# A change to a kernel

A Trainium2 kernel in raw Bass. Each change is traced through the code before it is run; then its result is given, and at the end why.

## The inputs

From the reference program:

~~~python
D_MODEL = 1024
BATCH = 1
SEQ = 256
DEPTH = 2
DEC_BATCH = 8
DEC_SEQ = 1
PAST_LEN = 2048
PAGE_SIZE = 128
A_HEADS = 6
A_NOPE = 64
A_ROPE = 32
A_VDIM = 64
Q_LORA = 256
KV_LORA = 128
ATTN_QBLOCK = 128
B_HEADS = 6
B_HDIM = 64
DIL_PATTERNS = ((128, 1), (512, 4), (2048, 16))
B_MAX_WINDOW = 2048
C_CH = 256
C_WIDTH = 31
A_WIDTH = A_HEADS * A_VDIM
B_WIDTH = B_HEADS * B_HDIM
MIX_WIDTH = A_WIDTH + B_WIDTH + C_CH
IN_COLS = Q_LORA + KV_LORA + A_ROPE + 3 * B_WIDTH + 2 * C_CH
PEER_HEADS = 8
N_KEYS = 128
N_EXPERTS = N_KEYS * N_KEYS
PEER_KDIM = 256
PEER_TOPK = 16
PEER_BLOCK = 128
ROPE_THETA = 10000.0
EPS = 1e-6
NEG_INF = -1e30
kernel_name = "hymba_mla_dilated_conformer_peer_step"
~~~

The reference program's inputs, by name, type and shape:

~~~text
x_prompt: float32 [1, 256, 1024]
x_sample: float32 [8, 1, 1024]
cache_kv_latent: float32 [2, 160, 128, 128]
cache_k_rope: float32 [2, 160, 128, 32]
state_win_k: float32 [2, 8, 2048, 6, 64]
state_win_v: float32 [2, 8, 2048, 6, 64]
state_conv: float32 [2, 8, 30, 256]
page_table: int32 [8, 16]
norm_mix: float32 [2, 1024]
w_in: float32 [2, 1024, 2080]
q_norm: float32 [2, 256]
w_uq: float32 [2, 256, 576]
kv_norm: float32 [2, 128]
w_ukv: float32 [2, 128, 768]
conv_w: float32 [2, 31, 256]
conv_b: float32 [2, 256]
conv_ln_g: float32 [2, 256]
conv_ln_b: float32 [2, 256]
w_out: float32 [2, 1024, 1024]
norm_ffn: float32 [2, 1024]
peer_wq: float32 [2, 1024, 2048]
peer_subkeys: float32 [2, 8, 2, 128, 128]
peer_u: float32 [2, 16384, 1024]
peer_v: float32 [2, 16384, 1024]
norm_final: float32 [1024]
~~~

## The kernel

This version passes the check below. Parts that the changes do not touch are left out, as marked.

~~~python
from contextlib import ExitStack
import numpy as np
import concourse.bass as bass
from concourse import mybir
F32 = mybir.dt.float32
F32R = mybir.dt.float32r
I32 = mybir.dt.int32
U32 = mybir.dt.uint32
ALU = mybir.AluOpType
ACT = mybir.ActivationFunctionType
AX = mybir.AxisListType.X
P = 128
D = 1024
KD = D // P
SEQ, NB = 256, 8
T = SEQ + NB
TOK = [(0, 128), (128, 128), (256, 8)]
DEPTH = 2
PAST, PAGE = 2048, 128
NPG = PAST // PAGE
NH = 6
HP = NH // 2
NOPE, ROPE, LAT = 64, 32, 128
HD = 64
QL = 256
CW, CC = 31, 256
CQ, CKV, KR, QB, KB, VB, GA, GB = 0, 256, 384, 416, 800, 1184, 1568, 1824
ZC = 2080
ZCH = [(0, 416), (416, 384), (800, 384), (1184, 384), (1568, 512)]
UQ = NH * (NOPE + ROPE)
SA, SB = float((NOPE + ROPE) ** -0.5), float(HD ** -0.5)
PH, NK, TOPK = 8, 128, 16
NSUB = 2 * PH
EPS = 1e-6
NEG = -1e30
DIL = (1, 4, 16)
UN = 4
JH = NK // 2
GG = 4
NGRP = SEQ // GG
EXP_TILE = (21, 49, 31)
SLOT_TILE = {0: 28, 1: 57}
PT_TILE, PR_TILE = 39, 41
PAST_STEP = (0, 1, 2, 3, 5, 6, 8, 9)
WINDOW_STEP = (8, 9, 10)
PART_STEP = 11
V_HALF = NK // UN // 2 + 1
HB_TILE, GZ_TILE, GY_TILE, STEP = 1, 6, 44, 4
XO = ((0, 1, 2), (2, 0, 1))
# ... lines 50 to 103 left out
JOBS = job_plan()
NUM = {name: n for n, (name, _) in enumerate(JOBS)}
LATE = {("slot", 0): 6, ("pT",): 7, ("pr",): 6, ("slot", 1): 7, ("hB", 0): 4, ("hB", 1): 5, ("gy",): 6}
BANK = [LATE.get(name, n % 8) for n, (name, _) in enumerate(JOBS)]
PRIOR = [max([m for m in range(n) if BANK[m] == BANK[n]], default=None) for n in range(len(JOBS))]
READ = {}
for _n, (_name, _who) in enumerate(JOBS):
    READ[_name] = (_who, sum(w == _who for _, w in JOBS[:_n + 1]))
def program(nc, A, C, outs):
    (y_p, y_s, lat_p, kr_p, wk_p, wv_p, cv_p, lat_s, kr_s, wk_s, wv_s, cv_s) = outs
    with ExitStack() as ctx:
        def sb(name, shape, dt=F32):
            return ctx.enter_context(nc.sbuf_tensor(name, shape, dt))
        layer_sems = []
        def sem(name):
            s = ctx.enter_context(nc.semaphore(name))
            layer_sems.append(s)
            return s
        now = [0]
        def pair(name):
            return [ctx.enter_context(nc.semaphore(f"{name}{i}")) for i in range(DEPTH)]
        X = sb("X", [P, 3, D])
        ident = sb("ident", [P, P])
        iota = sb("iota", [P, P])
# ... lines 128 to 149 left out
        BIG = SEQ * P
        TAIL = 968
        big = sb("big", [P, BIG + TAIL])
        O_HT, O_HP, O_SLOT = 8192, 8192 + KD * T, 8192 + KD * T + 4096
        with nc.sbuf_tensor("region", [P, O_SLOT + 3 * T], F32) as region:
            pass
        hT = region[:, O_HT:O_HT + KD * T].rearrange("p (k t) -> p k t", k=KD)
# ... lines 157 to 173 left out
        G = big[:, 0:BIG].rearrange("p (q t j) -> p q t j", q=2, j=JH)
        at = [0]
        def cut(n):
            a = at[0]
            at[0] += n
            assert at[0] <= BIG + TAIL, at[0]
            return big[:, a:a + n]
# ... lines 181 to 183 left out
        W_AT = at[0]
# ... lines 185 to 189 left out
        qbT = qkT[:, 0:HP * T].rearrange("p (g t) -> p g t", g=HP)
# ... lines 191 to 221 left out
        yt = z[:, :, 0:CC]
# ... lines 223 to 293 left out
        ps = ctx.enter_context(nc.psum_tensor("ps", [P, 8, 512], F32))
# ... lines 295 to 299 left out
        w_ld = [[ctx.enter_context(nc.semaphore(f"weights_{n}{i}")) for n in ("even", "odd")] for i in range(DEPTH)]
        w_first = [[ctx.enter_context(nc.semaphore(f"first_weights{n}_{i}")) for n in range(2)] for i in range(DEPTH)]
# ... lines 302 to 351 left out
        row_ld = [[ctx.enter_context(nc.semaphore(f"u_or_v_loaded{k}_{i}")) for k in range(UN)] for i in range(DEPTH)]
# ... lines 353 to 372 left out
        f_gld = ctx.enter_context(nc.semaphore("final_gain_loaded"))
        store = ctx.enter_context(nc.semaphore("store"))
        past_ld = ctx.enter_context(nc.semaphore("past_loaded"))
        pastb_ld = ctx.enter_context(nc.semaphore("past_second_half_loaded"))
        pastr_ld = ctx.enter_context(nc.semaphore("past_second_half_rope_loaded"))
        erow_u_ld = [ctx.enter_context(nc.semaphore(f"u_rows_gathered{b}")) for b in range(NB)]
        erow_v_ld = [ctx.enter_context(nc.semaphore(f"v_rows_gathered{b}")) for b in range(NB)]
        rows_ready = ctx.enter_context(nc.semaphore("past_rows_ready"))
        scp_ld = ctx.enter_context(nc.semaphore("sample_scores_spread"))
        tq_ld = ctx.enter_context(nc.semaphore("sample_tops_paired"))
        past_asked = ctx.enter_context(nc.semaphore("past_asked"))
        consts_ld = ctx.enter_context(nc.semaphore("consts_loaded"))
        identR_set = ctx.enter_context(nc.semaphore("identity_r_set"))
        hsel_set = ctx.enter_context(nc.semaphore("head_selector_set"))
        ones_set = ctx.enter_context(nc.semaphore("ones_set"))
        pool_done = ctx.enter_context(nc.semaphore("gpsimd_at_layer_end"))
        cleared = ctx.enter_context(nc.semaphore("layer_cleared"))
        begun = ctx.enter_context(nc.semaphore("layer_begun"))
        x_ready = ctx.enter_context(nc.semaphore("first_rows_final"))
        f_out, f_y = (ctx.enter_context(nc.semaphore(n)) for n in
                                     ("final_stored", "final_y"))
        moved = {"V": moved_v, "A": moved_a}
        def wait_moved(eng, *name):
            who, n = READ[name]
            eng.wait_ge(moved[who][now[0]], n)
        def bank(*name):
            return ps[:, BANK[NUM[name]]]
        def arrive(eng, *name):
            eng.wait_ge(product[now[0]], NUM[name] + 1)
            return bank(*name)
        def layer_begin(eng, l):
            now[0] = l
            if l:
                eng.wait_ge(cleared, l)
                eng.nop().then_inc(begun, 1)
        def L(name, l):
            a = A[name][bass.ds(l, 1)]
            names = " ".join("abcdef"[:len(a.shape) - 1])
            return a.rearrange(f"o {names} -> (o {names.split(' ')[0]}) {' '.join(names.split(' ')[1:])}")
        def O(ap, l):
            a = ap[bass.ds(l, 1)]
            names = "abcdef"[:len(a.shape) - 1]
            return a.rearrange(f"o {' '.join(names)} -> (o {names[0]}) {' '.join(names[1:])}")
        WCH = ([("w_in", c0, n) for c0, n in ZCH] + [("w_out", 512 * c, 512) for c in range(2)]
               + [("peer_wq", 512 * c, 512) for c in range(4)])
        W_LAST = [NUM["z", c, 2] + 1 for c in range(5)] + [NUM["xo", c, XO[c][2]] + 1 for c in range(2)]
        W_LAST += [NUM["pq", 4 * c + 3] + 1 for c in range(4)]
        def wview(n):
            k = WCH[n][2]
            at_n = wslot[n % 2] if n >= 2 else big[:, W_AT + n * 3328:W_AT + n * 3328 + 3328]
            return at_n[:, 0:KD * k].rearrange("p (k c) -> p k c", k=KD)
        block = ctx.enter_context(nc.Block())
        @block.sync
        def _(sp):
            sp.dma_start(ident[:, :], C["ident"]).then_inc(consts_ld, 16)
            sp.dma_start(iota[:, :], C["iota"]).then_inc(consts_ld, 16)
            sp.dma_start(rope[:, :, :], C["rope"]).then_inc(consts_ld, 16)
            sp.dma_start(sub[:, :], C["sub"]).then_inc(consts_ld, 16)
# ... lines 431 to 439 left out
            for l in range(DEPTH):
                now[0] = l
                def load_w(n):
                    if n in (5, 6):
                        sp.wait_ge(product[now[0]], NUM["ol", 2 * n - 5] + 1)
                    elif n >= 4:
                        sp.wait_ge(product[now[0]], W_LAST[n - 2])
                    name, c0, k = WCH[n]
                    src = L(name, l).rearrange("(k p) c -> p k c", p=P)[:, :, c0:c0 + k]
                    sp.dma_start(wview(n), src).then_inc(w_ld[now[0]][n % 2], 16)
                def window_rows(name, b, d):
                    lo = PAST - 128 * d
                    rows = L(name, l)[b, lo:PAST, :, :]
                    return rows.rearrange("(k r) h c -> k r (h c)", r=d)[:, 0, :]
                def load_gain(m):
                    with nc.allow_non_contiguous_dma(reason="per-channel gains, a few KB"):
                        sp.dma_start(g_mix, L("norm_mix", m).rearrange("(k p) -> p k", p=P)).then_inc(gm_ld[m], 16)
                def load_first(m, i):
                    n, k = i // KD, i % KD
                    name, c0, cols = WCH[n]
                    sp.dma_start(wview(n)[:, k, :], L(name, m)[P * k:P * k + P, c0:c0 + cols]).then_inc(w_first[m][n], 16)
# ... lines 461 to 486 left out
                def load_kw(b):
                    if b >= 1:
                        wait_moved(sp, "qbc", b - 1)
                    for i, d in enumerate(DIL):
                        sp.dma_start(kw[:, i, :], window_rows("state_win_k", b, d)).then_inc(kw_ld, 16)
                def load_vw(b):
                    if b >= 2:
                        sp.wait_ge(product[now[0]], NUM["ol", (1152 * (b - 1) - 1) // 2048] + 1)
                    for i, d in enumerate(DIL):
                        sp.dma_start(vw_of[b][:, i, :], window_rows("state_win_v", b, d)).then_inc(vw_ld[b], 16)
# ... lines 497 to 523 left out
                def load_row(src, j, k):
                    sp.dma_start(rows_t[k], src[:, bass.ds(j, 1), :].rearrange("i o d -> i (o d)")).then_inc(row_ld[now[0]][k], 16)
# ... lines 526 to 541 left out
                with sp.Fori(0, NB - 1) as b:
                    u_tiles(b, False)
                u_tiles(NB - 1, True)
                def v_tiles(it):
                    for k in range(UN):
                        sp.wait_ge(v_low[now[0]], it * (2 * UN) + (2 * k + 2))
                        load_row(v_l, it * UN + (k + UN), k)
# ... lines 549 to 587 left out
                def load_past(b, name, done):
                    row = bass.IndirectOffsetOnAxis(ap=pidx[:, b:b + 1].bitcast(U32), axis=0)
                    dst = past_of[b] if name == "cache_kv_latent" else pastr[:, b % 4]
                    pool.indirect_dma_start(dst.rearrange("p g c -> p (g c)"), None,
                                            A[name].rearrange("l n (s t) c -> (l n s) (t c)", s=8), row).then_inc(done, 16)
# ... lines 593 to 595 left out
                def put(dst, src):
                    pool.dma_start(dst, src).then_inc(store, 16)
                    n_st[0] += 16
                def put_tokens(prompt, sample, col, n, rows=2):
                    for t in range(2):
                        put(O(prompt, l)[0, 128 * t:128 * t + 128], z[:, t, col:col + n])
                    put(sample, z[0:NB, 2, col:col + n])
# ... lines 603 to 639 left out
                def gather(name, b, done):
                    row = bass.IndirectOffsetOnAxis(ap=eidx[:, b:b + 1].bitcast(U32), axis=0)
                    pool.indirect_dma_start(gath[b % 2], None, A[name].rearrange("l e d -> (l e) d"), row).then_inc(done, 16)
# ... lines 643 to 649 left out
                    if b < 2:
                        pool.wait_ge(gz_ready[now[0]], NB - 1 + b)
                    else:
                        pool.wait_ge(gy_used[now[0]], b // 2)
                    gather("peer_v", b, erow_v_ld[b])
                pool.nop().then_inc(pool_done, 1)
        @block.tensor
        def _(pe):
            def begin(*name):
                n = NUM[name]
                if PRIOR[n] is not None:
                    wait_moved(pe, *JOBS[PRIOR[n]][0])
                return ps[:, BANK[n]]
            def turn(*name, parts):
                o = begin(*name)
                for src, rows, cols, c0 in parts:
                    mm = pe.transpose(o[0:cols, c0:c0 + rows], src, ident[0:rows, 0:rows])
                mm.then_inc(product[now[0]], 1)
            def dense(name, parts, n_out, cols, conv=False, each=None):
                o = begin(*name)
                for i, (lhs, rhs) in enumerate(parts):
                    if each:
                        wait_moved(pe, each, i)
                    if conv and i == 2 * HP:
                        wait_moved(pe, "ycT", 1)
                    mm = pe.matmul(o[0:n_out, 0:cols], lhs, rhs, start=(i == 0), stop=(i == len(parts) - 1))
                mm.then_inc(product[now[0]], 1)
            def dense_few(name, parts, n_out, cols):
                o = begin(*name)
                sub = cols // 4
                for i, (lhs, rhs) in enumerate(parts):
                    for g in range(4):
                        mm = pe.matmul(o[32 * g:32 * g + n_out, sub * g:sub * g + sub], lhs, rhs[:, sub * g:sub * g + sub],
                                       start=(i == 0), stop=(i == len(parts) - 1), skip_group_check=True)
                mm.then_inc(product[now[0]], 1)
            def tokens(src, c0, n=128):
                return [(src[0:m, t, c0:c0 + n], m, n, t0) for t, (t0, m) in enumerate(TOK)]
            pe.wait_ge(consts_ld, 16 * 24)
            pe.wait_ge(ones_set, 1)
            pe.wait_ge(identR_set, 1)
            for l in range(DEPTH):
                layer_begin(pe, l)
                pe.wait_ge(hn_ready, 3)
                for k in range(KD):
                    turn("hT", k, parts=tokens(hn, k * 128))
                for c, (c0, n) in enumerate(ZCH):
                    if c < 2:
                        pe.wait_ge(w_first[l][c], 16 * KD)
                    else:
                        pe.wait_ge(w_ld[now[0]][c % 2], 16 * (c // 2))
                    for t, (t0, m) in enumerate(TOK):
                        parts = [(hT[:, k, t0:t0 + m], wview(c)[:, k, :]) for k in range(KD)]
                        if t < 2:
                            dense(("z", c, t), parts, m, n, each="hT" if c == 0 and t == 0 else None)
                        else:
                            dense_few(("z", c, t), parts, m, n)
                pe.wait_ge(lat_ready, 1)
                for k in range(2):
                    turn("cqT", k, parts=tokens(z, CQ + 128 * k))
                pe.wait_ge(lat_ready, 3)
                turn("ckvT", parts=tokens(z, CKV))
                turn("krT", parts=[(krr[0:m, t, :, :].rearrange("p r c -> p (r c)"), m, 128, t0) for t, (t0, m) in enumerate(TOK)])
                pe.wait_ge(uq_ld, 48)
                turn("ukT", parts=[(wuk[:, 128 * g:128 * g + 128], 128, 128, g * 128) for g in range(HP)])
                wait_moved(pe, "cqT", 1)
                for t, (t0, m) in enumerate(TOK):
                    for n in range(2):
                        dense(("q", t, n), [(cqT[:, k, t0:t0 + m], wuq[:, k, n * 288:(n + 1) * 288]) for k in range(2)], m, 288)
                pe.wait_ge(qk_ready, 1)
                for g in range(HP):
                    turn("qbT", g, parts=tokens(z, QB + 128 * g))
                for g in range(HP):
                    turn("kbT", g, parts=tokens(z, KB + 128 * g))
                pe.wait_ge(q_ready, 1)
                for g in range(HP):
                    turn("qnT", g, parts=tokens(q, 128 * g))
                for g, hs in enumerate((4, 2)):
                    turn("qrT", g, parts=tokens(q, NH * NOPE + 128 * g, 32 * hs))
                turn("qrS", parts=[(qrr[0:NB, h, :, :].rearrange("p r c -> p (r c)"), NB, 128, h * NB)
                                   for h in range(NH)])
                wait_moved(pe, "qnT", HP - 1)
                for h in range(NH):
                    r0 = 64 * (h % 2)
                    dense(("qlT", h), [(ukT[r0:r0 + 64, h // 2, :], qnT[r0:r0 + 64, h // 2, :])], 128, T)
                for t in range(2):
                    dense(("va", t), [(ckvT[:, 128 * t:128 * t + 128], wuv)], 128, 384)
                pe.wait_ge(conv_ld, 32)
# ... lines 737 to 741 left out
                    turn("gT", c, parts=tokens(z, GA + 128 * c))
                wait_moved(pe, "qlT", NH - 1)
                wait_moved(pe, "va", 1)
                def scores(u):
                    o = begin("S", u)
                    h = u % NH
                    for i, c0 in ((0, 0), (1, 128)):
                        K = 128 * (i + 1)
                        qs = slice(128 * i, 128 * i + 128)
                        if u < NH:
                            r0 = 32 * (h % 4)
                            pe.matmul(o[:, c0:c0 + K], qlT[:, h, qs], ckvT[:, 0:K], start=True, stop=False)
                            mm = pe.matmul(o[:, c0:c0 + K], qrT[r0:r0 + 32, h // 4, qs], krT[r0:r0 + 32, 0:K], start=False, stop=True)
                        else:
                            r0 = 64 * (h % 2)
                            mm = pe.matmul(o[:, c0:c0 + K], qbT[r0:r0 + 64, h // 2, qs], kbT[r0:r0 + 64, h // 2, 0:K], start=True, stop=True)
                    mm.then_inc(product[now[0]], 1)
                def turn_probs(u):
                    if u < NH:
                        pe.wait_ge(exp_ready, u + 1)
                    else:
                        pe.wait_ge(cnt_ready, u - NH + 1)
                    turn("PT", u, parts=[(prob[:, u % 2, 128 * i:128 * i + 128], 128, 128, 128 * i) for i in range(3)])
                def mix_values(u):
                    wait_moved(pe, "PT", u)
                    o = begin("O", u)
                    v = [va[:, t, 64 * u:64 * u + 64] if u < NH else z[:, t, VB + 64 * (u - NH):VB + 64 * (u - NH) + 64] for t in range(2)]
                    pt = probT[:, u % 2, :]
                    pe.matmul(o[:, 0:64], pt[:, 0:128], v[0], start=True, stop=True)
                    pe.matmul(o[:, 64:128], pt[:, 128:256], v[0], start=True, stop=False)
                    pe.matmul(o[:, 64:128], pt[:, 256:384], v[1], start=False, stop=True).then_inc(product[now[0]], 1)
                def turn_past(b):
                    if b == 0:
                        pe.wait_ge(past_ld, l * (16 * NB) + 16 * NB)
                    if b == 4:
                        pe.wait_ge(pastb_ld, l * (16 * 4) + 16 * 4)
                    for g in range(4):
                        turn("cT", b, g, parts=[(past_of[b][:, 4 * g + i, :], 128, 128, 128 * i) for i in range(4)])
                    if b == 4:
                        pe.wait_ge(pastr_ld, l * (16 * 4) + 16 * 4)
                    turn("rT", b, parts=[(pastr[:, b % 4, 4 * g:4 * g + 4, :].rearrange("p g c -> p (g c)"), 128, 128, 128 * g) for g in range(4)])
                def score_past(b):
                    wait_moved(pe, "rT", b)
                    o = begin("SC", b)
                    for g in range(4):
                        pe.matmul(o[32 * g:32 * g + 32, :], qlS[:, b, :], cT[:, g, :], start=True, stop=False, skip_group_check=True)
                    for i in range(4):
                        for g in range(4):
                            mm = pe.matmul(o[32 * g:32 * g + NH, 128 * i:128 * i + 128], qrB[:, b, i, :], rT[:, g, :],
                                           start=False, stop=True, skip_group_check=True)
                    mm.then_inc(product[now[0]], 1)
                def turn_past_probs(b):
                    pe.wait_ge(lexp_ready, b + 1)
                    turn("PP", b, parts=[(Pm[:, 128 * i:128 * i + 128], 128, 128, 128 * i) for i in range(4)])
                def mix_past(b):
                    wait_moved(pe, "PP", b)
                    o = begin("ol", b)
                    for i in range(4):
                        for g in range(4):
                            mm = pe.matmul(o[32 * g:32 * g + 32, 0:LAT], PPs[:, b % 2, i, 32 * g:32 * g + 32], past_of[b][:, 4 * g + i, :],
                                           start=(i == 0), stop=(i == 3), skip_group_check=True)
                    mm.then_inc(product[now[0]], 1)
                def mix_window(n):
                    o = begin("ow", n)
                    pe.matmul(o[:, 0:386], zer, z[0:NB, 2, QB:QB + 386], start=True, stop=False, skip_group_check=True)
                    for d in range(4):
                        rows = NB if d == 3 else P
                        for g in range(4):
# ... lines 810 to 812 left out
                            val = z[0:NB, 2, VB:VB + 384] if d == 3 else vw_of[b][:, d, :]
                            pe.matmul(o[32 * g:32 * g + NH, 0:384], STw[0:rows, b, d, :], val, start=False, stop=False, skip_group_check=True)
                        for g in range(4):
                            mm = pe.matmul(o[32 * g:32 * g + NH, 384:386], STw[0:rows, 4 * n + g, d, :], ones[0:rows, 0:2],
                                           start=False, stop=(d == 3), skip_group_check=True)
                    mm.then_inc(product[now[0]], 1)
                pe.wait_ge(spread_set, 1)
                o = begin("ext")
                pe.matmul(o[0:NB, 0:48], ckvT[:, SEQ:T], qlS[:, :, 0:NH], start=True, stop=False)
                pe.matmul(o[0:NB, 0:48], krT[0:32, SEQ:T], qrB[0:32, :, 0, :], start=False, stop=True).then_inc(product[now[0]], 1)
                for s in range(2 * NH + 2):
                    if s < 2 * NH:
# ... lines 825 to 831 left out
                    if s < NB:
                        dense(("qbc", s), [(ident[0:NB, s:s + 1].to_broadcast([NB, P]), z[0:NB, 2, QB:QB + 384])], 128, 384)
                    if s >= 2:
                        mix_values(s - 2)
# ... lines 836 to 851 left out
                    if s == WINDOW_STEP[2] + 2:
                        wait_moved(pe, "ow", 1)
                        o = begin("owT")
                        for h in range(NH):
                            r0 = 64 * (h % 2)
                            for n, src in enumerate((owS, owS2)):
                                c0 = NB * (h // 2) + 4 * n
                                mm = pe.matmul(o[r0:r0 + 64, c0:c0 + 4], src[:, 64 * h:64 * h + 64],
                                               ident.rearrange("p (g h) -> p h g", g=4)[:, h, :], start=True, stop=True, skip_group_check=True)
                        mm.then_inc(product[now[0]], 1)
                        pe.wait_ge(wout_ready, 1)
                        turn("wT", parts=[(ein[:, 0:4, :].rearrange("p g h -> p (g h)"), NB, 128, 0)])
                    if s == WINDOW_STEP[2] + 3:
                        pe.wait_ge(wsel_ready, 1)
                        wait_moved(pe, "ol", NB - 1)
                        o = begin("olT")
                        pe.matmul(o[:, 0:48], z[0:NB, 2, CKV:CKV + LAT], wnew.rearrange("p b h -> p (b h)"), start=True, stop=False, skip_group_check=True)
                        for b in range(NB):
                            mm = pe.matmul(o[:, NH * b:NH * b + NH], olr[:, b, :], wsel[:, b, :], start=False, stop=True, skip_group_check=True)
                        mm.then_inc(product[now[0]], 1)
                wait_moved(pe, "O", 2 * NH - 1)
                for g in range(2 * HP):
                    turn("mT", g, parts=[(oAB[:, t, 128 * g:128 * g + 128], 128, 128, 128 * t) for t in range(2)])
                wait_moved(pe, "olT")
                o = begin("os")
                for h in range(NH):
                    r0 = 64 * (h % 2)
                    mm = pe.matmul(o[r0:r0 + 64, NB * (h // 2):NB * (h // 2) + NB], wuv[:, HD * h:HD * h + HD], olT[:, :, h],
                                   start=True, stop=True, skip_group_check=True)
                mm.then_inc(product[now[0]], 1)
                pe.wait_ge(y_ready, 1)
                for t, (t0, m) in enumerate(TOK):
                    turn("yt", t, parts=[(yT[:, c, t0:t0 + m], 128, m, 128 * c) for c in range(2)])
                pe.wait_ge(ln_ready, 3)
                for c in range(2):
                    turn("ycT", c, parts=tokens(yt, 128 * c))
                wait_moved(pe, "mT", 5)
                wait_moved(pe, "os")
                for c in range(2):
                    pe.wait_ge(w_ld[now[0]][(5 + c) % 2], 16 * ((5 + c) // 2))
                    for t in XO[c]:
                        t0, m = TOK[t]
                        parts = [(mixT[:, k, t0:t0 + m], wview(5 + c)[:, k, :]) for k in range(KD)]
                        if t < 2:
                            dense(("xo", c, t), parts, m, 512, conv=(c == 0 and t == 0))
                        else:
                            dense_few(("xo", c, t), parts, m, 512)
                pe.wait_ge(hn_ready, 6)
                for k in range(KD):
                    turn("fT", k, parts=tokens(hf, k * 128))
                pe.wait_ge(sk_ld, 16 * NSUB)
                for g in range(4):
                    turn("skT", g, parts=[(sk[:, 4 * g + i, :], 128, 128, 128 * i) for i in range(4)])
                for g in range(5):
                    if g < 4:
                        w = 7 + g
                        pe.wait_ge(w_ld[now[0]][w % 2], 16 * (w // 2))
                        for n in range(4 * g, 4 * g + 4):
                            dense(("pq", n), [(wview(w)[:, k, 128 * (n % 4):128 * (n % 4) + 128], hT[:, k, :]) for k in range(KD)], 128, T,
                                  each="fT" if n == 0 else None)
                    if g:
                        wait_moved(pe, "pq", 4 * g - 1)
                        for t in (2, 0, 1):
                            t0, m = TOK[t]
                            o = begin("s", t, g - 1)
                            for i in range(4):
                                n = 4 * g - 4 + i
                                mm = pe.matmul(o[0:m, 128 * i:128 * i + 128], pqT[:, n, t0:t0 + m], skT[:, n, :], start=True, stop=True)
                            mm.then_inc(product[now[0]], 1)
                def slots(t):
                    m = TOK[t][1]
                    turn("slot", t, parts=[(sel[0:m, t, s, :], m, 128, 128 * s) for s in range(3)])
                def turn_u(j):
                    pe.wait_ge(row_ld[now[0]][j % UN], 16 * (j // UN + 1))
                    for half in range(2):
                        if j >= 2:
                            pe.wait_ge(uT_low, 2 * (j - 2) + half + 1)
                        for i in range(4):
                            c = 4 * half + i
                            u0 = 1024 * (j % UN) + 128 * c
                            mm = pe.transpose(ps[:, 2 * (j % 2) + half, 128 * i:128 * i + 128].bitcast(F32R), rows_r[:, u0:u0 + 128], identR[:, :])
                        mm.then_inc(turned, 1)
                def z_of(j):
                    if j >= 2:
                        pe.wait_ge(gelu_done, j - 1)
                    for half in range(2):
                        pe.wait_ge(uT_low, 2 * j + half + 1)
                        for c in range(4 * half, 4 * half + 4):
                            for n, (a, b) in enumerate(((0, 0), (0, 1), (1, 0))):
                                mm = pe.matmul(ps[:, 4 + j % 2, 0:SEQ], uT[j % 2][a][:, 128 * c:128 * c + 128], hp[b][:, c, :],
                                               start=(c == 0 and n == 0), stop=(c == KD - 1 and n == 2))
                    mm.then_inc(z_prod, 1)
                def gates(g):
                    pe.wait_ge(hotA_ready, g + 1)
                    pe.wait_ge(hotB_ready, g + 1)
                    pe.wait_ge(hotC_ready, g + 1)
                    if g >= 2:
                        pe.wait_ge(g_used, g - 1)
                        pe.wait_ge(g_moved, g - 1)
                    for k in range(GG):
                        mm = pe.matmul(ps[:, 6 + g % 2, 128 * k:128 * k + 128], hotA[g % 2][:, k, :], hotB[g % 2][:, k, :], start=True, stop=True)
                    mm.then_inc(g_prod, 1)
                wait_moved(pe, "s", 1, 3)
# ... lines 955 to 976 left out
                def y_of(j):
                    pe.wait_ge(w_ready[now[0]], j + 1)
                    for half in range(2):
                        pe.wait_ge(v_low[now[0]], 2 * j + half + 1)
                        for t in range(2):
                            for n, (a, b) in enumerate(((0, 0), (0, 1), (1, 0))):
                                mm = pe.matmul(ps[:, 2 * half + t, :], wp[j % UN][a][:, 128 * t:128 * t + 128],
                                               vp[j % 2][b][:, 512 * half:512 * half + 512], start=(j == 0 and n == 0),
                                               stop=(j == NK - 1 and n == 2), skip_group_check=True)
                        mm.then_inc(y_prod[now[0]], 1)
                pe.wait_ge(uT_low, 2 * NK)
                for j in range(NK):
                    y_of(j)
                    if j == HB_TILE:
# ... lines 991 to 993 left out
                        for half in range(2):
                            o = begin("hB", half)
                            for i in range(4):
                                mm = pe.matmul(o[:, 128 * i:128 * i + 128], hSx[:, 4 * half + i, :, :].rearrange("p b i -> p (b i)"),
                                               ident[:, :], start=True, stop=True)
                            mm.then_inc(product[now[0]], 1)
                    b = (j - GY_TILE) // STEP
                    if 0 <= b < NB and b % 2 and j == GY_TILE + STEP * b:
                        if b == 1:
                            pe.wait_ge(coef_ready[now[0]], NB)
                            o_y = begin("gy")
                        pe.wait_ge(erow_v_ld[b - 1], l * 16 + 16)
                        pe.wait_ge(erow_v_ld[b], l * 16 + 16)
                        for half in range(2):
                            for i in range(2):
                                g = 2 * half + i
                                mm = pe.matmul(o_y[32 * g:32 * g + NB, 0:512], coef[:, b - 1 + i, :], gath[i][:, 512 * half:512 * half + 512],
                                               start=(b == 1), stop=(b == NB - 1), skip_group_check=True)
                        mm.then_inc(product[now[0]] if b == NB - 1 else gy_used[now[0]], 1)
                pe.wait_ge(product[now[0]], len(JOBS))
        @block.scalar
        def _(act):
            def read(*name):
                who, n = READ[name]
                seen[0] += 1
                assert who == "A" and n == seen[0], name
                return arrive(act, *name)
# ... lines 1021 to 1023 left out
            for l in range(DEPTH):
                layer_begin(act, l)
                seen[0] = 0
                def first_norm(dst, n):
                    act.wait_ge(x_ready, 2 * l + n)
                    act.activation(dst[:, 0, :], X[:, 0, :], ACT.Square, scale=float(D ** -0.5), accum_out=stat[:, 0:1]).then_inc(sqa_ready, 1)
                    act.wait_ge(sqa_ready, n)
                    act.activation(stat[:, 0:1], stat[:, 0:1], ACT.Sqrt, bias=stat[:, 12:13]).then_inc(std_ready, 1)
                def roots(k, cols):
                    act.wait_ge(sq_ready, k[0])
                    act.activation(stat[:, cols], stat[:, cols], ACT.Sqrt).then_inc(std_ready, 1)
# ... lines 1035 to 1037 left out
                for k in range(1, KD, 2):
                    o = read("hT", k)
                    act.activation(hT[:, k, :], o[:, 0:T], ACT.Copy, scale=g_mix[:, k:k + 1]).then_inc(moved_a[now[0]], 1)
                act.wait_ge(small_ld, 16 * 9)
                act.wait_ge(pad_set, 2)
# ... lines 1043 to 1097 left out
                for s in range(2 * NH + 2):
# ... lines 1099 to 1114 left out
                    if 1 <= s <= 2 * NH:
                        o = read("PT", s - 1)
                        act.copy(probT[:, (s - 1) % 2, :], o[:, 0:384]).then_inc(moved_a[now[0]], 1)
                    if s - 1 in PAST_STEP:
# ... lines 1119 to 1149 left out
                for t, (t0, m) in enumerate(TOK):
                    o = read("yt", t)
                    act.copy(yt[0:m, t, :], o[0:m, 0:CC]).then_inc(moved_a[now[0]], 1)
                roots((4,), slice(9, 12))
                for c in range(2):
# ... lines 1155 to 1164 left out
                for k in range(1, KD, 2):
                    o = read("fT", k)
                    act.activation(hT[:, k, :], o[:, 0:T], ACT.Copy, scale=g_ffn[:, k:k + 1]).then_inc(moved_a[now[0]], 1)
                for g in range(4):
                    o = read("skT", g)
                    act.copy(skT[:, 4 * g:4 * g + 4, :].rearrange("p n c -> p (n c)"), o[:, 0:512]).then_inc(moved_a[now[0]], 1)
                wait_moved(act, "fT", KD - 2)
                wait_moved(act, "fT", KD - 1)
                act.copy(hS, hT[:, :, SEQ:T])
                act.copy(hp[0], hT[:, :, 0:SEQ]).then_inc(h_high, 1)
                for g in range(5):
                    if g < 4:
# ... lines 1177 to 1184 left out
                def slots(t):
                    t0, m = TOK[t]
                    o = read("slot", t)
                    act.copy(slotT[:, :, t0:t0 + m], o[:, 0:384].rearrange("p (s c) -> p s c", s=3)[:, :, 0:m]).then_inc(moved_a[now[0]], 1)
                def turned_high(j):
                    for half in range(2):
                        act.wait_ge(turned, 2 * j + half + 1)
                        act.copy(uT[j % 2][0][:, 512 * half:512 * half + 512], ps[:, 2 * (j % 2) + half, :]).then_inc(uT_high, 1)
                def onehots(g):
                    if g >= 1:
                        act.wait_ge(hotC_ready, g)
                    for k in range(2):
                        act.activation(hotB[g % 2][:, 2 + k, :], iota[:, :], ACT.Abs, bias=slotT[:, 1, GG * g + 2 + k:GG * g + 3 + k], scale=-1.0).then_inc(dist_ready, 1)
                    for k in range(2):
                        tk = slice(GG * g + 2 + k, GG * g + 3 + k)
                        act.wait_ge(dist_ready, 2 * g + k + 2)
                        e = act.activation(hotB[g % 2][:, 2 + k, :], hotB[g % 2][:, 2 + k, :], ACT.Relu, bias=slotT[:, 2, tk], scale=nw[:, tk])
                    e.then_inc(hotC_ready, 1)
# ... lines 1203 to 1241 left out
                def v_parts(j):
                    act.wait_ge(row_ld[now[0]][j % UN], 16 * (NK // UN + j // UN + 1))
                    for half in range(2):
                        if j >= 2:
                            act.wait_ge(y_prod[now[0]], 2 * (j - 2) + half + 1)
                        h = slice(512 * half, 512 * half + 512)
                        act.copy(vp[j % 2][0][:, h], rows_t[j % UN][:, h]).then_inc(v_high[now[0]], 1)
                def w_parts(j):
                    if j >= UN:
                        act.wait_ge(y_prod[now[0]], 2 * (j - UN) + 2)
                    act.copy(wp[j % UN][0], G[:, j // JH, :, j % JH]).then_inc(w_high[now[0]], 1)
# ... lines 1253 to 1278 left out
        def _(dve):
            steps, seen, last_tap = [0], [0], [0, 0]
            def step(ins):
                steps[0] += 1
                ins.then_inc(vstep[now[0]], 1)
                return steps[0]
            def settle():
                dve.wait_ge(vstep[now[0]], steps[0])
            def read(*name):
                who, n = READ[name]
                seen[0] += 1
                assert who == "V" and n == seen[0], name
                return arrive(dve, *name)
            def square(dst, t):
                m = TOK[t][1]
                dve.tensor_tensor_reduce(dst[0:m, t, :], X[0:m, t, :], X[0:m, t, :], 1.0 / D, EPS, ALU.mult, ALU.add,
                                         stat[0:m, t:t + 1]).then_inc(sq_ready, 1)
            def rotate(x1, x2, cos, sin, ta, tb):
                step(dve.tensor_tensor(ta, x1, sin, ALU.mult))
                step(dve.tensor_tensor(tb, x2, sin, ALU.mult))
                settle()
                step(dve.tensor_tensor(x1, x1, cos, ALU.mult))
                step(dve.tensor_tensor(x2, x2, cos, ALU.mult))
                settle()
                step(dve.tensor_tensor(x1, x1, tb, ALU.subtract))
                return dve.tensor_tensor(x2, x2, ta, ALU.add)
# ... lines 1305 to 1307 left out
            dve.memset(stat[:, 12:13], EPS).then_inc(x_ready, 1)
            dve.tensor_copy(identR[:, :], ident[:, :]).then_inc(identR_set, 1)
            dve.tensor_reduce(hsel[:, 0:32], ident.rearrange("p (g h) -> p h g", g=4), AX, ALU.add).then_inc(hsel_set, 1)
            dve.wait_ge(hsel_set, 1)
            dve.tensor_reduce(hsel[:, 32:33], hsel[:, NH:32], AX, ALU.add)
            dve.tensor_scalar(pidx[:, :], pages[:, :], 8.0, sub[:, 0:1], ALU.mult, ALU.add).then_inc(rows_ready, 1)
            for l in range(DEPTH):
# ... lines 1315 to 1329 left out
                def plain(dst, t):
                    m = TOK[t][1]
                    dve.tensor_scalar(dst[0:m, t, :], X[0:m, t, :], stat[0:m, t:t + 1], None, ALU.mult).then_inc(hn_ready, 1)
                norm(hn, 1, 1, plain)
                dve.wait_ge(gm_ld[now[0]], 16)
                for k in range(0, KD, 2):
                    o = read("hT", k)
                    dve.tensor_scalar(hT[:, k, :], o[:, 0:T], g_mix[:, k:k + 1], None, ALU.mult).then_inc(moved_v[now[0]], 1)
                dve.wait_ge(small_ld, 16 * 9)
                wait_moved(dve, "z", 0, 2)
# ... lines 1340 to 1357 left out
                def cut3(a, n):
                    return a[:, 0:3 * n].rearrange("p (t c) -> p t c", t=3)
# ... lines 1360 to 1382 left out
                for g in range(HP):
                    o = read("qbT", g)
                    dve.tensor_copy(qbT[:, g, :], o[:, 0:T]).then_inc(moved_v[now[0]], 1)
                for g in range(HP):
                    o = read("kbT", g)
# ... lines 1388 to 1406 left out
                def tap(n):
                    j, c = n // 2, n % 2
                    y, x, w = yT[:, c, 0:SEQ], gT[:, c, j:j + SEQ], cwT[:, c, j:j + 1]
                    if j == 0:
                        last_tap[c] = step(dve.tensor_scalar(y, x, w, g_cb[:, c:c + 1], ALU.mult, ALU.add))
                    else:
                        dve.wait_ge(vstep[now[0]], last_tap[c])
                        last_tap[c] = step(dve.scalar_tensor_tensor(y, x, w, y, ALU.mult, ALU.add))
                def past_max(b):
                    o = arrive(dve, "SC", b)
                    step(dve.tensor_reduce(mxs[:, b:b + 1], o[:, 0:512], AX, ALU.max))
                    settle()
                    dve.tensor_scalar(nms[:, b:b + 1], mxs[:, b:b + 1], -SA, None, ALU.mult).then_inc(nms_ready, 1)
                def window_scores(b):
                    o = read("qbc", b)
                    dve.wait_ge(kw_ld, 48 * (b + 1))
                    step(dve.tensor_tensor(kprod, kw[:, 0:2, :], o[:, 0:384].unsqueeze(1).to_broadcast([P, 2, 384]), ALU.mult))
                    dve.tensor_tensor(kpr2, kw[:, 2, :], o[:, 0:384], ALU.mult).then_inc(moved_v[now[0]], 1)
                    settle()
                    step(dve.tensor_reduce(STw[:, b, 0:2, :], kprod.rearrange("p d (h c) -> p d h c", h=NH), AX, ALU.add))
                    wait_moved(dve, "qbc", b)
                    step(dve.tensor_reduce(STw[:, b, 2, :], kpr2.rearrange("p (h c) -> p h c", h=NH), AX, ALU.add))
                    settle()
                def window_new():
                    step(dve.tensor_tensor(kprod[0:NB, 0, :], z[0:NB, 2, QB:QB + 384], z[0:NB, 2, KB:KB + 384], ALU.mult))
                    settle()
                    step(dve.tensor_reduce(kprod[0:NB, 1, 0:NH], kprod[0:NB, 0, :].rearrange("p (h c) -> p h c", h=NH), AX, ALU.add))
                    step(dve.tensor_scalar(kpr2[0:NB, 0:NB], ident[0:NB, 0:NB], -1.0, -NEG, ALU.add, ALU.mult))
                    settle()
                    step(dve.tensor_tensor(STw[0:NB, :, 3, :], kprod[0:NB, 1, 0:NH].unsqueeze(1).to_broadcast([NB, NB, NH]),
                                           kpr2[0:NB, 0:NB].unsqueeze(2).to_broadcast([NB, NB, NH]), ALU.add))
                    settle()
                    dve.tensor_reduce(smx.rearrange("p (b h) -> p b h", b=NB), STw.rearrange("p b g h -> p b h g"), AX, ALU.max).then_inc(smx_ready, 1)
                def window_diag():
                    o = read("mx")
                    dve.tensor_reduce(smc[0:48, 0:1], o[0:48, 0:128], AX, ALU.max).then_inc(moved_v[now[0]], 1)
                    wait_moved(dve, "mx")
                    dve.tensor_scalar(sdg[0:48, :], ident[0:48, 0:48], smc[0:48, 0:1], None, ALU.mult).then_inc(sdg_ready, 1)
                def window_less_max():
                    o = read("mb")
                    for b in range(NB):
                        e = dve.tensor_tensor(STw[:, b, :, :], STw[:, b, :, :], o[:, NH * b:NH * b + NH].unsqueeze(1).to_broadcast([P, 4, NH]), ALU.subtract)
                        if b < NB - 1:
                            step(e)
                    e.then_inc(moved_v[now[0]], 1)
                def window_probs():
                    dve.wait_ge(sexp_ready, 1)
                    new = STw[:, :, 3, :]
                    dve.tensor_scalar(new, new, float(len(DIL)), None, ALU.mult).then_inc(stw_ready, 1)
# ... lines 1456 to 1480 left out
                def window_sums(n):
                    o = arrive(dve, "ow", n)
                    step(dve.tensor_tensor(rdw[:, n:n + 1], o[:, 384:385], hsel[:, 32:33], ALU.add))
                    settle()
                    dve.reciprocal(rdw[:, n:n + 1], rdw[:, n:n + 1]).then_inc(wden_ready, 1)
                def window_out():
                    o = read("owT")
                    dve.tensor_copy(mixT[:, 3:6, SEQ:T], o[:, 0:24].rearrange("p (g b) -> p g b", g=3)).then_inc(moved_v[now[0]], 1)
                def part_weights():
                    o = read("wT")
                    dve.tensor_tensor(wsel, hsel[:, 0:NH].unsqueeze(1).to_broadcast([P, NB, NH]),
                                      o[:, 0:NB].unsqueeze(2).to_broadcast([P, NB, NH]), ALU.mult).then_inc(moved_v[now[0]], 1)
                    wait_moved(dve, "wT")
                    dve.nop().then_inc(wsel_ready, 1)
                o = read("ext")
                dve.tensor_tensor(extT, o[0:NB, 0:48].rearrange("p (b h) -> p b h", b=NB),
                                  ident[0:NB, 0:NB].unsqueeze(2).to_broadcast([NB, NB, NH]), ALU.mult).then_inc(moved_v[now[0]], 1)
                wait_moved(dve, "ext")
                step(dve.tensor_reduce(snew, extT.rearrange("p b h -> p h b"), AX, ALU.add))
# ... lines 1500 to 1571 left out
                for t, (t0, m) in enumerate(TOK):
                    wait_moved(dve, "yt", t)
                    step(dve.bn_stats(bnst[0:m, t, 0:6], yt[0:m, t, :]))
                    settle()
# ... lines 1576 to 1586 left out
                for c in range(2):
# ... lines 1588 to 1591 left out
                    dve.tensor_tensor(mixT[:, 6 + c, :], ycs[:, 2, :], ycs[:, c, :], ALU.mult).then_inc(moved_v[now[0]], 1)
                    wait_moved(dve, "ycT", c)
                for c in range(2):
                    for t in XO[c]:
# ... lines 1596 to 1610 left out
                for k in range(0, KD, 2):
                    o = read("fT", k)
                    dve.tensor_scalar(hT[:, k, :], o[:, 0:T], g_ffn[:, k:k + 1], None, ALU.mult).then_inc(moved_v[now[0]], 1)
                def top16(*rows):
                    done = [steps[0]] * len(rows)
                    def each(op):
                        for i, r in enumerate(rows):
                            dve.wait_ge(vstep[now[0]], done[i])
                            done[i] = step(op(*r))
# ... lines 1620 to 1653 left out
                def first(t, g):
                    wait_moved(dve, "s", t, g)
                    return top16(*[(top[:, t, i, :], topi[:, t, i, :].bitcast(U32), sc[:, t, i, :]) for i in range(4 * g, 4 * g + 4)])
# ... lines 1657 to 1713 left out
                for g in range(3):
# ... lines 1715 to 1717 left out
                    if g == 0:
                        dve.wait_ge(h_high, 1)
                        dve.tensor_tensor(hp[1], hT[:, :, 0:SEQ], hp[0], ALU.subtract).then_inc(h_low, 1)
                def turned_low(j):
                    for half in range(2):
                        h = slice(512 * half, 512 * half + 512)
                        dve.wait_ge(uT_high, 2 * j + half + 1)
                        dve.tensor_tensor(uT[j % 2][1][:, h], ps[:, 2 * (j % 2) + half, :], uT[j % 2][0][:, h], ALU.subtract).then_inc(uT_low, 1)
                def onehots(g):
                    if g == 0:
                        wait_moved(dve, "slot", 1)
                    if g >= 2:
                        dve.wait_ge(g_prod, g - 1)
                    ta = slotT[:, 0, GG * g:GG * g + GG].unsqueeze(2).to_broadcast([P, GG, P])
                    dve.tensor_tensor(hotA[g % 2], iota[:, :].unsqueeze(1).to_broadcast([P, GG, P]), ta, ALU.is_equal).then_inc(hotA_ready, 1)
                    for k in range(2):
                        tk = slice(GG * g + k, GG * g + k + 1)
                        e = dve.tensor_scalar(hotB[g % 2][:, k, :], iota[:, :], slotT[:, 1, tk], slotT[:, 2, tk], ALU.is_equal, ALU.mult)
                    e.then_inc(hotB_ready, 1)
                def gate_rows(g):
                    dve.wait_ge(g_prod, g + 1)
                    dve.wait_ge(gelu_done, JH + g + 1)
                    if g < NGRP - 1:
                        dve.wait_ge(g_moved, g + 1)
                    o = ps[:, 6 + g % 2, :].rearrange("p (a b) -> p a b", a=GG)
                    a = G[:, 0, GG * g:GG * g + GG, :]
                    dve.tensor_tensor(a, a, o[:, :, 0:JH], ALU.mult)
                    a = G[:, 1, GG * g:GG * g + GG, 0:g + 1]
                    dve.tensor_tensor(a, a, o[:, :, JH:JH + g + 1], ALU.mult).then_inc(g_used, 1)
# ... lines 1747 to 1750 left out
                for j in range(NK):
# ... lines 1752 to 1763 left out
                    if j == PT_TILE:
                        dve.tensor_copy(rsel.rearrange("p (b k) -> p b k", b=NB),
                                        ident[0:TOPK, 0:TOPK].unsqueeze(1).to_broadcast([TOPK, NB, TOPK])).then_inc(rsel_set, 1)
                    if j == PR_TILE:
                        o = read("pr")
# ... lines 1769 to 1780 left out
                def v_low_part(j):
                    for half in range(2):
                        h = slice(512 * half, 512 * half + 512)
                        dve.wait_ge(v_high[now[0]], 2 * j + half + 1)
                        dve.tensor_tensor(vp[j % 2][1][:, h], rows_t[j % UN][:, h], vp[j % 2][0][:, h], ALU.subtract).then_inc(v_low[now[0]], 1)
                def w_low_part(j):
                    dve.wait_ge(w_high[now[0]], j + 1)
                    dve.tensor_tensor(wp[j % UN][1], G[:, j // JH, :, j % JH], wp[j % UN][0], ALU.subtract).then_inc(w_ready[now[0]], 1)
# ... lines 1789 to 1829 left out
                    def gained(dst, t):
                        m = TOK[t][1]
                        dve.scalar_tensor_tensor(dst[0:m, t, :], X[0:m, t, :], stat[0:m, t:t + 1], gfin[0:m, :], ALU.mult, ALU.mult).then_inc(f_y, 1)
                    dve.wait_ge(f_gld, 16)
                    norm(fin, 3, 7, gained)
def constants():
# ... lines 1836 to 1850 left out
    return {
        "ident": np.eye(P, dtype=f),
        "iota": np.tile(np.arange(P, dtype=f), (P, 1)),
# ... lines 1854 to 1858 left out
_OUTS = [(1, SEQ, D), (NB, 1, D), (DEPTH, 1, SEQ, LAT), (DEPTH, 1, SEQ, ROPE), (DEPTH, 1, SEQ, NH, HD), (DEPTH, 1, SEQ, NH, HD),
         (DEPTH, 1, CW - 1, CC), (DEPTH, NB, 1, LAT), (DEPTH, NB, 1, ROPE), (DEPTH, NB, PAST, NH, HD), (DEPTH, NB, PAST, NH, HD),
         (DEPTH, NB, CW - 1, CC)]
def kernel(**inputs):
# ... lines 1863 to 1866 left out
    for name, a in inputs.items():
        a = np.ascontiguousarray(a)
        arrays[f"in_{name}"] = a
        A[name] = nc.dram_tensor(f"in_{name}", a.shape, mybir.dt.from_np(a.dtype), kind="ExternalInput").ap()
    for name, a in constants().items():
        arrays[f"const_{name}"] = a
        C[name] = nc.dram_tensor(f"const_{name}", a.shape, F32, kind="ExternalInput").ap()
    outs = [nc.dram_tensor(f"out_{i}", s, F32, kind="ExternalOutput").ap() for i, s in enumerate(_OUTS)]
# ... lines 1875 to 1878 left out
~~~

## The check

Each version is built for the chip and then run in the instruction-level simulator with its race detector on. The run must end, and the outputs must be finite and agree with the reference within bounds. A version can fail by a data race, a semaphore race, a deadlock, NaN or inf, wrong values, a read of memory that it has not written, or a refusal by the build. The simulator fills memory that was never written with NaN and refuses most reads of bytes that still belong to an earlier tile.

## Change 1, to the kernel above

~~~diff
--- before.py
+++ after.py
@@ -665,6 +665,10 @@
                 for src, rows, cols, c0 in parts:
                     mm = pe.transpose(o[0:cols, c0:c0 + rows], src, ident[0:rows, 0:rows])
                 mm.then_inc(product[now[0]], 1)
+            def keep_busy(name, n):
+                o = begin(*name)
+                for i in range(n):
+                    pe.matmul(o[:, 0:512].rearrange("p (a b) -> p a b", a=4), ident[:, :], iota[:, :].unsqueeze(1).to_broadcast([P, 4, P]), start=True, stop=True)
             def dense(name, parts, n_out, cols, conv=False, each=None):
                 o = begin(*name)
                 for i, (lhs, rhs) in enumerate(parts):
@@ -689,6 +693,8 @@
             pe.wait_ge(identR_set, 1)
             for l in range(DEPTH):
                 layer_begin(pe, l)
+                if l:
+                    keep_busy(("hT", 5), 5)
                 pe.wait_ge(hn_ready, 3)
                 for k in range(KD):
                     turn("hT", k, parts=tokens(hn, k * 128))
@@ -715,6 +721,7 @@
                 for t, (t0, m) in enumerate(TOK):
                     for n in range(2):
                         dense(("q", t, n), [(cqT[:, k, t0:t0 + m], wuq[:, k, n * 288:(n + 1) * 288]) for k in range(2)], m, 288)
+                keep_busy(("qbT", 0), 2)
                 pe.wait_ge(qk_ready, 1)
                 for g in range(HP):
                     turn("qbT", g, parts=tokens(z, QB + 128 * g))
@@ -757,6 +764,8 @@
                             mm = pe.matmul(o[:, c0:c0 + K], qbT[r0:r0 + 64, h // 2, qs], kbT[r0:r0 + 64, h // 2, 0:K], start=True, stop=True)
                     mm.then_inc(product[now[0]], 1)
                 def turn_probs(u):
+                    if u >= 5:
+                        keep_busy(("PT", u), 2)
                     if u < NH:
                         pe.wait_ge(exp_ready, u + 1)
                     else:
@@ -879,9 +888,11 @@
                     mm = pe.matmul(o[r0:r0 + 64, NB * (h // 2):NB * (h // 2) + NB], wuv[:, HD * h:HD * h + HD], olT[:, :, h],
                                    start=True, stop=True, skip_group_check=True)
                 mm.then_inc(product[now[0]], 1)
+                keep_busy(("yt", 0), 2)
                 pe.wait_ge(y_ready, 1)
                 for t, (t0, m) in enumerate(TOK):
                     turn("yt", t, parts=[(yT[:, c, t0:t0 + m], 128, m, 128 * c) for c in range(2)])
+                keep_busy(("ycT", 0), 3)
                 pe.wait_ge(ln_ready, 3)
                 for c in range(2):
                     turn("ycT", c, parts=tokens(yt, 128 * c))
@@ -896,6 +907,7 @@
                             dense(("xo", c, t), parts, m, 512, conv=(c == 0 and t == 0))
                         else:
                             dense_few(("xo", c, t), parts, m, 512)
+                keep_busy(("fT", 0), 5)
                 pe.wait_ge(hn_ready, 6)
                 for k in range(KD):
                     turn("fT", k, parts=tokens(hf, k * 128))
~~~

### Trace

1. The hunks in order.
 - `keep_busy(name, n)` is new: `begin(*name)`, then n matmuls from `ident` and a broadcast `iota` into columns 0:512 of that job's bank, with no increment.
 - Layer start, `l` = 1 only: `("hT", 5)`, 5 matmuls before `hn_ready`.
 - After the `q` products: `("qbT", 0)`, 2, before `qk_ready`.
 - `turn_probs(u)`, u >= 5: `("PT", u)`, 2, before `exp_ready` or `cnt_ready`.
 - After `os`: `("yt", 0)`, 2, before `y_ready`. After `yt`: `("ycT", 0)`, 3, before `ln_ready`.
 - After `xo`: `("fT", 0)`, 5, before `hn_ready` 6.

2. Are the operands legal? The stationary operand is `ident[:, :]`, 128 x 128 F32. The moving operand is `iota[:, :].unsqueeze(1).to_broadcast([P, 4, P])`, 128 partitions by 4 x 128 = 512 elements with a zero step, F32 too. The output is 512 F32 = 2048 bytes, exactly one bank, and `rearrange("p (a b) -> p a b", a=4)` matches the shape (4, 128). The Trainium skill's PSUM page allows one bank per matmul. Both operands are in SBUF and the output in PSUM.

3. Who writes `ident` and `iota`? The sync engine loads both, counting on `consts_ld`, and PE waits `pe.wait_ge(consts_ld, 16 * 24)` before the layer loop. Printed later uses, such as those in `onehots`, only read `iota`. Both are defined before the first filler.

4. Do the counters shift? `product` is incremented only by real jobs, and `arrive` waits for `NUM[name] + 1`. The filler has no `then_inc`, so no count moves: `hT` 0 still brings 1, and the closing `len(JOBS)` still holds. A reader cannot take filler for data, since the real job's increment follows the real transpose on the same queue; the PSUM page says TensorE writes land in issue order.

5. Could moving `begin` ahead of a wait deadlock? For `qbT` 0, PE formerly waited for `qk_ready`, then for the move of `PRIOR`. Now the order is reversed, then `begin` repeats. No PE increment stands between the two waits in either order, so the set of conditions to be met before PE advances is unchanged. The same holds for PT 5, a middle PT 8, the last PT 11, and for `yt`, `ycT` and `fT`. Nothing that the `PRIOR` mover needs is placed behind the filler.

6. Can the filler overwrite live data? `begin` waits for `JOBS[PRIOR[n]]`, the last earlier job in that bank. In all but the first use no other job lies between filler and its own transpose. For `fT` 0 the `xo` result in the bank, if one is there, must have been moved first. For PT u the guard is the wait that directly preceded the transpose anyway. A second reader outliving the mover's increment would need unseen lines; the visible cases (`SC` maximum, then `nms_ready`; `ow` sums, then `wden_ready`) place the extra reader first.

7. Layer 1's start has no such guard. `hT` comes first in PE's order, so with `hT` 5 as job 5 its bank is 5 and `PRIOR` is None; `job_plan` is left out, but the printed order agrees. What last used bank 5 in layer 0? `z_of(127)` used 4 + 127 % 2 = 5, then `("hB", 1)`, whose `LATE` bank is 5. `y_of` uses `2 * half + t`, banks 0 to 3, and `gy` bank 6. Thus the late reads that update X concern banks 0 to 3 and 6, not 5.

8. Is the `hB` read finished? It is issued at j = 1. Its rows feed the sample dot products, and PE waits `coef_ready` >= NB at j = 48 before `gy`; `sample_gates` is partly left out, and that link is read from names. After that, `layer_begin` waits for `cleared` >= 1 before the filler. The gelu reads of bank 5 precede `hB`: ACT issues `w_parts` after them, and `y_of` waits for the `w_ready` that follows. Five writes to bank 5 therefore meet no visible reader. Bank 0 would have raised a different question.

9. Do the written bits matter? Each filler matmul has `start=True, stop=True`, overwriting and setting bits across the bank. The real jobs are transposes that overwrite; later accumulations in those banks open with a `start` that is true at their first matmul, such as `start=(i == 0)` or an explicit `start=True`. In `mix_window` the zero product has `start=True` over 0:386 before any `start=False`. No accumulation group is open in the filler's bank, since the next write is a fresh job.

10. Stale columns? `hT` readers take 0:T = 264, all written by tokens (128 + 128 + 8); PT readers take 0:384, written by three blocks; `yt` takes 0:CC. Filler values are 0 to 127, finite, and never reach a reader.

11. Weighing: the riskiest access is the layer 1 write to bank 5, closed by `eng.wait_ge(cleared, l)` together with the bank numbers of `y_of` and `gy`. Left over are unseen second readers and the exact clearing order. The forecast is a pass.

Verdict before the run: it passes the check (chance of passing: 87 in 100).

### Result

The version passed the check. It also gave the right result on a Trainium2 chip.

## Why change 1 passed

A near version failed with a data race:

~~~text
PsumBankConflict: PSUM bank conflict (core 0): DVE READ(ps) and the earlier PE WRITE(ps) both use PSUM bank 0, partitions 0-31, and nothing orders them: the earlier instruction is PE instruction #7335 and engine DVE is only synchronized with PE instructions through #7324.
Prior Instruction I-10729 :  PE Matmult out=[dt.float32@ps_set:[[4096, 128], [1, 512]]] in=[dt.float32@iota_set:[[128, 128], [0, 4], [1, 128]], dt.float32@ident_set:[[128, 128], [1, 128]]] start_tensor_calc=True stop_tensor_calc=True tile_size=(128, 128) tile_position=(0, 0) 
[cut]
~~~

From that version to this one:

~~~diff
--- before.py
+++ after.py
@@ -695,5 +695,5 @@
                 layer_begin(pe, l)
                 if l:
-                    keep_busy(("hT", 0), 5)
+                    keep_busy(("hT", 5), 5)
                 pe.wait_ge(hn_ready, 3)
                 for k in range(KD):
~~~

The weak place is the start of layer 1. There the filler runs before `pe.wait_ge(hn_ready, 3)`, and `begin` gives it no wait if the job is the first in its bank. The near version used `keep_busy(("hT", 0), 5)`. The message shows this writing PSUM bank 0 while a DVE read of bank 0, partitions 0-31, is unordered: DVE is synchronized with PE only through #7324, and the write is #7335. The DVE instruction is not named. It is likely the end-of-layer read of the layer 0 sums, which `y_of` leaves in `ps[:, 2 * half + t, :]`, banks 0 to 3. Both versions have `eng.wait_ge(cleared, l)`, so that wait does not order the read.

With `("hT", 5)` the filler goes to bank 5, if the unseen `JOBS` starts with the `hT` jobs, as PE's order suggests. Bank 5's last layer 0 user is `("hB", 1)`, issued at `HB_TILE` 1. PE waits `coef_ready` >= `NB` at tile 48; the link from that to the `hB` read is in left-out lines. Bank 0 is next written by the real `hT` 0, after `hn_ready`, which follows the final X. The PSUM page gives the rule: two engines on one bank and quadrant must be ordered, whichever bytes they touch. The other fillers only repeat a `PRIOR` wait earlier.

The trace in hindsight. Steps 7 and 8 decided it, by recounting bank 5 against banks 0 to 3 and 6. One attribution that the evidence does not support is in step 11: "closed by `eng.wait_ge(cleared, l)` together with the bank numbers". The near version had the same wait and still raced in bank 0, so `cleared` does not cover the DVE read; the bank number is what keeps the filler off it. Step 7 rested on the left-out `job_plan` for the bank of `hT` 5. Step 8 rested on names and called `sample_gates` partly left out, which is inexact, since no line of it is printed, and step 6 left unseen second readers open. The simulator pass found no unordered reader in the banks that the fillers use, and the separate chip run gave the right result.

To carry over. When extra matmuls are placed before a wait at a layer boundary, look up each bank's last reader in the previous layer, because `PRIOR` covers only one layer and a wait such as `cleared` need not cover a late DVE read.
